# Expert up-projection (u stage): three split products summed in one PSUM bank, Gelu straight from PSUM on the scalar engine, double-buffered hidden write-out

A Trainium2 kernel in raw Bass, reviewed for correctness before it was run.

## The reference

~~~python
import jax
import jax.numpy as jnp
from jax import lax
import numpy as np
D_MODEL = 2048
BATCH = 1
SEQ = 256
DEPTH = 1
DEC_BATCH = 1
DEC_SEQ = 32
PAST_LEN = 128
CHUNK = 64
D_CONV = 1024
CONV_WIDTH = 31
N_HEADS = 16
N_KV_HEADS = 4
HEAD_DIM = 64
GROUP = N_HEADS // N_KV_HEADS
D_ATTN = N_HEADS * HEAD_DIM
KV_DIM = N_KV_HEADS * HEAD_DIM
D_MIX = D_CONV + D_ATTN
IN_COLS = 2 * D_CONV + D_ATTN + 2 * KV_DIM
ROT_DIM = HEAD_DIM // 4
ROPE_THETA = 500000.0
WINDOW = 128
WINDOW_CHUNKS = WINDOW // CHUNK
N_MEM = 256
MEM_HEADS = 4
MEM_HEAD_DIM = 128
D_MEM = MEM_HEADS * MEM_HEAD_DIM
PEER_HEADS = 8
N_KEYS = 128
N_EXPERTS = N_KEYS * N_KEYS
PEER_DK = 256
PEER_TOPK = 16
PEER_BLOCK = 256
EPS = 1e-6
NEG = -1e30
kernel_name = "hymba_conformer_swa_peer_stream_step"
def rmsnorm(x, g):
    xf = x.astype(jnp.float32)
    y = xf * lax.rsqrt(jnp.mean(xf * xf, axis=-1, keepdims=True) + EPS)
    return (y * g.astype(jnp.float32)).astype(x.dtype)
def layernorm(x, g, b):
    xf = x.astype(jnp.float32)
    mu = jnp.mean(xf, axis=-1, keepdims=True)
    var = jnp.mean(jnp.square(xf - mu), axis=-1, keepdims=True)
    y = (xf - mu) * lax.rsqrt(var + EPS) * g.astype(jnp.float32) + b.astype(jnp.float32)
    return y.astype(x.dtype)
def partial_rope(x, pos):
    half = ROT_DIM // 2
    inv_freq = jnp.power(jnp.float32(ROPE_THETA), -(2.0 * jnp.arange(half, dtype=jnp.float32)) / ROT_DIM)
    ang = pos.astype(jnp.float32)[:, None] * inv_freq[None, :]
    cos = jnp.cos(ang)[None, :, None, :]
    sin = jnp.sin(ang)[None, :, None, :]
    xr = x[..., :ROT_DIM].astype(jnp.float32)
    x1, x2 = xr[..., :half], xr[..., half:]
    rot = jnp.concatenate([x1 * cos - x2 * sin, x2 * cos + x1 * sin], axis=-1).astype(x.dtype)
    return jnp.concatenate([rot, x[..., ROT_DIM:]], axis=-1)
def sink_gqa_attention(q, k, v, sinks, mask):
    lead = q.shape[:-3]
    tq, hd = q.shape[-3], q.shape[-1]
    qg = q.reshape(lead + (tq, N_KV_HEADS, GROUP, hd))
    s = jnp.einsum('...qkgd,...skd->...kgqs', qg, k).astype(jnp.float32) * (hd ** -0.5)
    if mask is not None:
        s = jnp.where(mask, s, NEG)
    sink = jnp.broadcast_to(sinks.astype(jnp.float32).reshape(N_KV_HEADS, GROUP, 1, 1), s.shape[:-1] + (1,))
    p = jax.nn.softmax(jnp.concatenate([s, sink], axis=-1), axis=-1)[..., :-1]
    o = jnp.einsum('...kgqs,...skd->...qkgd', p.astype(v.dtype), v)
    return o.reshape(lead + (tq, N_HEADS, hd))
def swa_prompt(q, k, v, sinks):
    b, t = q.shape[:2]
    nc = t // CHUNK
    qc = q.reshape(b, nc, CHUNK, N_HEADS, HEAD_DIM)
    def band(a):
        ac = a.reshape(b, nc, CHUNK, N_KV_HEADS, HEAD_DIM)
        ap = jnp.pad(ac, ((0, 0), (WINDOW_CHUNKS, 0), (0, 0), (0, 0), (0, 0)))
        return jnp.concatenate([ap[:, j:j + nc] for j in range(WINDOW_CHUNKS + 1)], axis=2)
    kb, vb = band(k), band(v)
    offs = jnp.repeat(jnp.arange(WINDOW_CHUNKS + 1) - WINDOW_CHUNKS, CHUNK)
    key_chunk = jnp.arange(nc)[:, None] + offs[None, :]
    mask = (key_chunk >= 0)[None, :, None, None, None, :]
    o = sink_gqa_attention(qc, kb, vb, sinks, mask)
    return o.reshape(b, t, D_ATTN)
def conformer_conv(a, hist, dw_w, dw_b, ln_g, ln_b):
    glu = a[..., :D_CONV] * jax.nn.sigmoid(a[..., D_CONV:])
    xin = jnp.concatenate([hist.astype(glu.dtype), glu], axis=1)
    y = lax.conv_general_dilated(xin, dw_w[:, None, :].astype(xin.dtype), window_strides=(1,), padding='VALID',
                                 dimension_numbers=('NWC', 'WIO', 'NWC'), feature_group_count=D_CONV)
    y = jax.nn.silu(layernorm(y + dw_b, ln_g, ln_b))
    return y, xin[:, -(CONV_WIDTH - 1):]
def memory_kv(mem, norm_mem_g, w_ck, w_cv):
    b = mem.shape[0]
    mn = rmsnorm(mem, norm_mem_g)
    mk = (mn @ w_ck).reshape(b, -1, MEM_HEADS, MEM_HEAD_DIM)
    mv = (mn @ w_cv).reshape(b, -1, MEM_HEADS, MEM_HEAD_DIM)
    return mk, mv
def cross_attention(xn, mk, mv, w_cq, w_co):
    b, t = xn.shape[:2]
    q = (xn @ w_cq).reshape(b, t, MEM_HEADS, MEM_HEAD_DIM)
    s = jnp.einsum('bqhd,bshd->bhqs', q, mk).astype(jnp.float32) * (MEM_HEAD_DIM ** -0.5)
    p = jax.nn.softmax(s, axis=-1)
    o = jnp.einsum('bhqs,bshd->bqhd', p.astype(mv.dtype), mv).reshape(b, t, D_MEM)
    return o @ w_co
def peer_ffn(xn, w_q, sub_keys, u, v):
    b, t, d = xn.shape
    n = b * t
    xf = xn.reshape(n, d)
    q = (xf @ w_q).reshape(n, PEER_HEADS, 2, PEER_DK // 2)
    s = jnp.einsum('nhpd,hpkd->nhpk', q, sub_keys).astype(jnp.float32)
    sv, si = lax.top_k(s, PEER_TOPK)
    cand = (sv[:, :, 0, :, None] + sv[:, :, 1, None, :]).reshape(n, PEER_HEADS, PEER_TOPK * PEER_TOPK)
    cidx = (si[:, :, 0, :, None] * N_KEYS + si[:, :, 1, None, :]).reshape(n, PEER_HEADS, PEER_TOPK * PEER_TOPK)
    tv, tsel = lax.top_k(cand, PEER_TOPK)
    eidx = jnp.take_along_axis(cidx, tsel, axis=-1).reshape(n, PEER_HEADS * PEER_TOPK)
    g = jax.nn.softmax(tv, axis=-1).reshape(n, PEER_HEADS * PEER_TOPK).astype(xn.dtype)
    nb = -(-n // PEER_BLOCK)
    pad = nb * PEER_BLOCK - n
    xb = jnp.pad(xf, ((0, pad), (0, 0))).reshape(nb, PEER_BLOCK, d)
    ib = jnp.pad(eidx, ((0, pad), (0, 0))).reshape(nb, PEER_BLOCK, PEER_HEADS * PEER_TOPK)
    gb = jnp.pad(g, ((0, pad), (0, 0))).reshape(nb, PEER_BLOCK, PEER_HEADS * PEER_TOPK)
    def expert_block(args):
        xt, it, gt = args
        act = jax.nn.gelu(jnp.einsum('nd,ned->ne', xt, u[it]), approximate=False) * gt
        return jnp.einsum('ne,ned->nd', act, v[it])
    y = lax.map(expert_block, (xb, ib, gb)).reshape(nb * PEER_BLOCK, d)[:n]
    return y.reshape(b, t, d)
def layer_forward(h, pos, conv_hist, swa_k_hist, swa_v_hist, mem_k, mem_v,
                  norm_mix_g, w_in, conv_dw_w, conv_dw_b, conv_ln_g, conv_ln_b, swa_sinks, w_out,
                  norm_cross_g, w_cq, w_co, norm_ffn_g, peer_wq, peer_subkeys, peer_u, peer_v):
    b, t = h.shape[:2]
    xn = rmsnorm(h, norm_mix_g)
    proj = xn @ w_in
    c0 = 2 * D_CONV
    a = proj[..., :c0]
    q = partial_rope(proj[..., c0:c0 + D_ATTN].reshape(b, t, N_HEADS, HEAD_DIM), pos)
    k = partial_rope(proj[..., c0 + D_ATTN:c0 + D_ATTN + KV_DIM].reshape(b, t, N_KV_HEADS, HEAD_DIM), pos)
    v = proj[..., c0 + D_ATTN + KV_DIM:].reshape(b, t, N_KV_HEADS, HEAD_DIM)
    if conv_hist is None:
        conv_hist = jnp.zeros((b, CONV_WIDTH - 1, D_CONV), dtype=a.dtype)
    conv_out, new_conv = conformer_conv(a, conv_hist, conv_dw_w, conv_dw_b, conv_ln_g, conv_ln_b)
    if swa_k_hist is None:
        attn_out = swa_prompt(q, k, v, swa_sinks)
        new_k, new_v = k[:, -WINDOW:], v[:, -WINDOW:]
    else:
        k_all = jnp.concatenate([swa_k_hist.astype(k.dtype), k], axis=1)
        v_all = jnp.concatenate([swa_v_hist.astype(v.dtype), v], axis=1)
        attn_out = sink_gqa_attention(q, k_all, v_all, swa_sinks, None).reshape(b, t, D_ATTN)
        new_k, new_v = k_all[:, -WINDOW:], v_all[:, -WINDOW:]
    h = h + jnp.concatenate([conv_out, attn_out], axis=-1) @ w_out
    h = h + cross_attention(rmsnorm(h, norm_cross_g), mem_k, mem_v, w_cq, w_co)
    h = h + peer_ffn(rmsnorm(h, norm_ffn_g), peer_wq, peer_subkeys, peer_u, peer_v)
    return h, new_conv, new_k, new_v
def setup_inputs(seed: int = 0) -> dict:
    key = jax.random.key(seed)
    ks = jax.random.split(key, 32)
    def nrm(k, shape, scale):
        return jax.random.normal(k, shape, jnp.float32) * scale
    def gain(k, shape):
        return 1.0 + 0.01 * jax.random.normal(k, shape, jnp.float32)
    return {
        "x_prompt": nrm(ks[0], (BATCH, SEQ, D_MODEL), 1.0),
        "x_sample": nrm(ks[1], (DEC_BATCH, DEC_SEQ, D_MODEL), 1.0),
        "mem_prompt": nrm(ks[2], (BATCH, N_MEM, D_MODEL), 1.0),
        "cache_conv": nrm(ks[3], (DEPTH, DEC_BATCH, CONV_WIDTH - 1, D_CONV), 0.5),
        "cache_swa_k": nrm(ks[4], (DEPTH, DEC_BATCH, WINDOW, N_KV_HEADS, HEAD_DIM), 1.0),
        "cache_swa_v": nrm(ks[5], (DEPTH, DEC_BATCH, WINDOW, N_KV_HEADS, HEAD_DIM), 1.0),
        "cache_mem_k": nrm(ks[6], (DEPTH, DEC_BATCH, N_MEM, MEM_HEADS, MEM_HEAD_DIM), 1.0),
        "cache_mem_v": nrm(ks[7], (DEPTH, DEC_BATCH, N_MEM, MEM_HEADS, MEM_HEAD_DIM), 1.0),
        "norm_mix_g": gain(ks[8], (DEPTH, D_MODEL)),
        "w_in": nrm(ks[9], (DEPTH, D_MODEL, IN_COLS), D_MODEL ** -0.5),
        "conv_dw_w": nrm(ks[10], (DEPTH, CONV_WIDTH, D_CONV), CONV_WIDTH ** -0.5),
        "conv_dw_b": nrm(ks[11], (DEPTH, D_CONV), 0.01),
        "conv_ln_g": gain(ks[12], (DEPTH, D_CONV)),
        "conv_ln_b": nrm(ks[13], (DEPTH, D_CONV), 0.01),
        "swa_sinks": nrm(ks[14], (DEPTH, N_HEADS), 0.5),
        "w_out": nrm(ks[15], (DEPTH, D_MIX, D_MODEL), D_MIX ** -0.5),
        "norm_cross_g": gain(ks[16], (DEPTH, D_MODEL)),
        "norm_mem_g": gain(ks[17], (DEPTH, D_MODEL)),
        "w_cq": nrm(ks[18], (DEPTH, D_MODEL, D_MEM), D_MODEL ** -0.5),
        "w_ck": nrm(ks[19], (DEPTH, D_MODEL, D_MEM), D_MODEL ** -0.5),
        "w_cv": nrm(ks[20], (DEPTH, D_MODEL, D_MEM), D_MODEL ** -0.5),
        "w_co": nrm(ks[21], (DEPTH, D_MEM, D_MODEL), D_MEM ** -0.5),
        "norm_ffn_g": gain(ks[22], (DEPTH, D_MODEL)),
        "peer_wq": nrm(ks[23], (DEPTH, D_MODEL, PEER_HEADS * PEER_DK), D_MODEL ** -0.5),
        "peer_subkeys": nrm(ks[24], (DEPTH, PEER_HEADS, 2, N_KEYS, PEER_DK // 2), (PEER_DK // 2) ** -0.5),
        "peer_u": nrm(ks[25], (DEPTH, N_EXPERTS, D_MODEL), D_MODEL ** -0.5),
        "peer_v": nrm(ks[26], (DEPTH, N_EXPERTS, D_MODEL), PEER_HEADS ** -0.5),
        "norm_final_g": gain(ks[27], (D_MODEL,)),
    }
def reference(x_prompt, x_sample, mem_prompt, cache_conv, cache_swa_k, cache_swa_v, cache_mem_k, cache_mem_v,
              norm_mix_g, w_in, conv_dw_w, conv_dw_b, conv_ln_g, conv_ln_b, swa_sinks, w_out,
              norm_cross_g, norm_mem_g, w_cq, w_ck, w_cv, w_co,
              norm_ffn_g, peer_wq, peer_subkeys, peer_u, peer_v, norm_final_g):
    pos_p = jnp.arange(x_prompt.shape[1], dtype=jnp.int32)
    pos_s = PAST_LEN + jnp.arange(x_sample.shape[1], dtype=jnp.int32)
    hp, hs = x_prompt, x_sample
    conv_p, k_p, v_p, mk_p, mv_p = [], [], [], [], []
    conv_s, k_s, v_s = [], [], []
    for l in range(DEPTH):
        lw = (norm_mix_g[l], w_in[l], conv_dw_w[l], conv_dw_b[l], conv_ln_g[l], conv_ln_b[l], swa_sinks[l], w_out[l],
              norm_cross_g[l], w_cq[l], w_co[l], norm_ffn_g[l], peer_wq[l], peer_subkeys[l], peer_u[l], peer_v[l])
        mk, mv = memory_kv(mem_prompt, norm_mem_g[l], w_ck[l], w_cv[l])
        hp, c_new, k_new, v_new = layer_forward(hp, pos_p, None, None, None, mk, mv, *lw)
        conv_p.append(c_new)
        k_p.append(k_new)
        v_p.append(v_new)
        mk_p.append(mk)
        mv_p.append(mv)
        hs, c_new, k_new, v_new = layer_forward(hs, pos_s, cache_conv[l], cache_swa_k[l], cache_swa_v[l],
                                                cache_mem_k[l], cache_mem_v[l], *lw)
        conv_s.append(c_new)
        k_s.append(k_new)
        v_s.append(v_new)
    y_prompt = rmsnorm(hp, norm_final_g)
    y_sample = rmsnorm(hs, norm_final_g)
    return (y_prompt, y_sample, jnp.stack(conv_p), jnp.stack(k_p), jnp.stack(v_p), jnp.stack(mk_p), jnp.stack(mv_p),
            jnp.stack(conv_s), jnp.stack(k_s), jnp.stack(v_s))
_drawn_inputs = setup_inputs
def setup_inputs(seed=0):
    import zlib
    import numpy as np
    out = dict(_drawn_inputs(seed))
    spreads = {}
    factors = {'norm_mix_g': 4.559,
     'conv_dw_b': 3.139,
     'conv_ln_g': 4.309,
     'conv_ln_b': 4.744,
     'swa_sinks': 64.0,
     'norm_cross_g': 8.0,
     'norm_mem_g': 5.651,
     'norm_ffn_g': 18.333,
     'norm_final_g': 31.669}
    for name, (base, spread) in spreads.items():
        noise = np.random.default_rng([zlib.crc32(name.encode()), seed]).standard_normal(out[name].shape)
        drawn = base * np.exp(spread * noise) if base else spread * noise
        out[name] = jnp.asarray(drawn.astype(out[name].dtype))
    for name, factor in factors.items():
        out[name] = (out[name] * factor).astype(out[name].dtype)
    return out
~~~

## The kernel before

This version passed the check below.

Parts that the change does not touch are left out, as marked.

~~~python
from contextlib import ExitStack, contextmanager
import concourse.bass as bass
import numpy as np
from concourse import mybir
F32 = mybir.dt.float32
F32R = mybir.dt.float32r
U32 = mybir.dt.uint32
ALU = mybir.AluOpType
ACT = mybir.ActivationFunctionType
AX = mybir.AxisListType
ds = bass.ds
P = 128
D = 2048
DT = D // P
NP_, NS = 256, 32
N = NP_ + NS
MEM = 256
CONV = 1024
CT = CONV // P
TAPS = 31
HIST = TAPS - 1
XW = HIST + NP_ + HIST + NS
YW = XW - HIST
S0 = HIST + NP_
HD = 64
CHUNK = 64
WINDOW = 128
PAST = 128
MH = 4
K16 = 16
NKEYS = 128
EPS = 1e-6
LOWEST = -3.0e38
ROT = 16
THETA = 500000.0
GLU0, VKQ0, MEM0, OUT0, CQ0, CO0, PQ0, U0, V0 = 0, 16, 28, 36, 52, 56, 60, 76, 204
SLOTS = V0 + 128
RAW = 4
AHEAD = 2
MEM_K0, MEM_STEP = 0, 4
MEM_PARTS = 8 * DT // MEM_STEP
MEM_TWICE = 12
CONV_VKQ = 3
LN_K0 = 6
SILU_K = {13: (0, 4), 15: (4, 8)}
CONV_HI_K = {14: (0, 2), 16: (2, 4), 17: (4, 6), 18: (6, 8)}
ROPE = (0, 2, 3, 4, 5, 1, 6, 7, 8, 9)
ROPE_EARLY = 5
RSTD = (1, 0, 0, 1, 0)
XROW_IT, HST_IT = 29, 30
NA = 32
NU = NP_ - NA
UNITS, HEADS = 18, 8
GROUP = P // NA
GROUPS = HEADS // GROUP
PICKS_A = GROUPS * K16
SAMPLE_UNIT, SAMPLE_PAIR = 16, 8
PAIR_ORDER = (0, 1, 4, 2, 5, 3, 6, 7, 8)
PICKS = 32
DC = D // 512
PQ_PARTS = {3: (0, 0), 4: (0, 1), 5: (1, 0), 6: (1, 1), 8: (2, 0), 9: (2, 1), 10: (3, 0), 11: (3, 1), 14: (8, 0)}
PQ_TOP, PQ_EXP, PQ_GATES = {6: 0, 11: 1}, {7: 0, 12: 1}, {7: 0, 12: 1}
PQ_PACK = {9: 0, 14: 1}
PQ_SUMS = {12: 8, 13: 8}
PARTS = {4: (8, 1), 8: (9, 0), 12: (9, 1), 16: (4, 0), 20: (4, 1), 24: (5, 0), 28: (5, 1), 31: (10, 0), 35: (10, 1), 38: (11, 0),
         42: (11, 1), 45: (6, 0), 49: (6, 1), 52: (7, 0), 56: (7, 1), 60: (12, 0), 64: (12, 1), 68: (13, 0), 73: (13, 1),
         77: (14, 0), 81: (14, 1), 85: (15, 0), 90: (15, 1), 95: (16, 0), 99: (16, 1), 103: (17, 0), 107: (17, 1)}
TOP = {12: 4, 28: 2, 42: 5, 56: 3, 73: 6, 90: 7, 107: 8}
EXP = {n + 1: p for n, p in TOP.items()}
GATES = {n + 2: p for n, p in TOP.items()}
PACK = {32: 2, 60: 3}
SUM_UNITS = ((1, 1), (1, 2), (1, 3), (0, 1), (1, 4), (1, 5), (0, 2), (0, 3), (1, 6), (1, 7), (0, 4), (0, 5), (0, 6), (0, 7))
SUMS = {1: 6, 2: 6, 3: 4, 5: 6, 6: 5, 7: 5, 15: 5, 17: 5, 19: 6, 31: 4, 32: 4, 33: 4, 36: 4, 37: 4, 39: 4, 40: 4, 41: 4,
        46: 4, 47: 4, 48: 4, 51: 4, 53: 4, 54: 4, 55: 4, 57: 4, 59: 5, 61: 5, 62: 6, 63: 5, 65: 5, 66: 6,
        76: 4, 78: 4, 79: 4, 80: 4, 82: 4, 84: 4, 86: 4, 88: 4, 93: 8, 94: 8, 96: 8, 98: 8}
DOT_SLOTS = list(range(10, 71, 4)) + [78, 82, 86, 90] + list(range(92, 116, 2))
A_DOTS = {n: g for g, n in enumerate(DOT_SLOTS)}
A_GELUS = {24: 0, 40: 1, 56: 2, 72: 3, 92: 4, 100: 5, 108: 6, 116: 7}
A_CHUNK = 4
WRITES = ((1, 0), (1, 1), (1, 2), (1, 3), (0, 0), (0, 1), (1, 4), (1, 5), (0, 2), (0, 3), (1, 6), (1, 7), (0, 4), (0, 5), (0, 6), (0, 7))
A_PICKS = {(1, 2): {2: 0, 4: 1}, (1, 3): {8: 2}, (0, 0): {8: 3}, (0, 1): {0: 4, 12: 5}, (1, 4): {0: 6, 4: 7}, (1, 5): {0: 8, 6: 9},
           (0, 2): {0: 10, 6: 11}, (0, 3): {0: 12, 6: 13}, (1, 6): {0: 14, 6: 15}, (1, 7): {0: 16, 8: 17}, (0, 4): {2: 18, 10: 19},
           (0, 5): {4: 20}, (0, 6): {0: 21, 4: 22, 9: 23, 13: 24}, (0, 7): {0: 25, 3: 26, 8: 27, 13: 28}}
A_CELLS = {(0, 1): 0, (1, 5): 1, (0, 3): 2, (1, 7): 3, (0, 5): 4}
V_DOTS = {2 * n: n for n in range(PICKS)}
V_GELU = 2 * PICKS
V_ADDS = {V_GELU + 1 + 13 * n // 8: n for n in range(PICKS)}
BLK = 8
NBLK = 128 // BLK
C_ID, C_ONE, C_IOTA, C_ROT, C_COS, C_SIN, C_TOK = 0, 128, 256, 384, 512, 800, 1088
C_W = 1091
Q_GMIX, Q_GCROSS, Q_GMEM, Q_GFFN, Q_GFIN, Q_CW, Q_CB, Q_LG, Q_LB, Q_SINK = 0, 16, 32, 48, 64, 80, 328, 336, 344, 352
Q_W = 364
class Own:
# ... lines 95 to 99 left out
    def wait(self, back=0):
        self.eng.wait_ge(self.sem, self.it + self.n - back)
    @contextmanager
    def loop(self, i, start, end, per):
# ... lines 104 to 129 left out
def build(nc, dr):
    swa, cross = swa_units(), cross_units()
    ctx = ExitStack()
    with ctx:
        def sb(where, name, shape, dt=F32):
            return where.enter_context(nc.sbuf_tensor(name, shape, dt))
        def sem(name):
            return ctx.enter_context(nc.semaphore(name))
# ... lines 138 to 200 left out
        with u:
# ... lines 202 to 224 left out
            sb(u, "over_ah", [P, 8 * NA])
            v12 = sb(u, "v12", [P, 2, K16])
            i12 = sb(u, "i12", [P, 2, K16], U32)
            i12f = sb(u, "i12f", [P, 2, K16])
            cand = sb(u, "cand", [P, K16, K16])
            tsel = sb(u, "tsel", [P, K16], U32)
            tab = sb(u, "tab", [P, 2, K16], U32)
            eqb = sb(u, "eqb", [P, 2, K16, K16])
            sb(u, "over_sun", [P, 272])
            with ExitStack() as o:
                xn = sb(o, "xn", [P, DT, NP_])
            sb(u, "over_al0", [P, 960])
            hsum = sb(u, "hsum", [P, 2, 2, NU])
            with ExitStack() as o:
                ring_a1 = sb(o, "ring_a1", [P, D])
            with ExitStack() as o:
                xs4 = sb(o, "xs4", [P, DT, P // NS, NS])
            with ExitStack() as o:
                hst = sb(o, "hst", [P, D])
        ring_a = (ring_a0, ring_a1)
        v = ExitStack()
        with v:
            sb(v, "over_ring", [P, 3 * D])
            hin, hin_a = sb(v, "hin", [P, BLK, NU]), sb(v, "hin_a", [P, BLK, NA])
            gin = sb(v, "gin", [P, BLK, NP_])
# ... lines 250 to 252 left out
        acc = ctx.enter_context(nc.psum_tensor("acc", [P, 4, 512], F32))
        mis = ctx.enter_context(nc.psum_tensor("mis", [P, 4, 512], F32))
# ... lines 255 to 291 left out
        eidx_ready, xs_ready, xrow_turned, xrow_out = sem("eidx_ready"), sem("xs_ready"), sem("xrow_turned"), sem("xrow_out")
        pick_in = [sem("pick_in0"), sem("pick_in1")]
        dot_done, sgelu_done, sact_ready, vsum_done = sem("dot_done"), sem("sgelu_done"), sem("sact_ready"), sem("vsum_done")
        hst_turned, hst_copied, hst_out, hst_in = sem("hst_turned"), sem("hst_copied"), sem("hst_out"), sem("hst_in")
        res_turned, part_in, part_sum = sem("res_turned"), sem("part_in"), sem("part_sum")
        routed, exp_done = sem("routed"), sem("exp_done")
        zeroed, zero_out, cells_ready = sem("zeroed"), sem("zero_out"), sem("cells_ready")
        xn_ready, xn_free, sums_ready = sem("xn_ready"), sem("xn_free"), sem("sums_ready")
        xs4_ready, own_ready, packed_in = sem("xs4_ready"), sem("own_ready"), sem("packed_in")
        pick_a_in = [sem("pick_a_in0"), sem("pick_a_in1")]
        dot_a_done, gelu_a_done, h_a_out = sem("dot_a_done"), sem("gelu_a_done"), sem("h_a_out")
        scattered = [sem("scattered0"), sem("scattered1")]
        half_out, gelu_done, h_out = sem("half_out"), sem("gelu_done"), sem("h_out")
        hg_in, prod_done, ah_done, act_ready = sem("hg_in"), sem("prod_done"), sem("ah_done"), sem("act_ready")
        pv_done, fin_in = sem("pv_done"), sem("fin_in")
        fin_sq, fin_sum, fin_root, y_ready, ys_ready = sem("fin_sq"), sem("fin_sum"), sem("fin_root"), sem("y_ready"), sem("ys_ready")
        ys_out = sem("ys_out")
        out_done = sem("out_done")
        def slot_no(base, i, s, stride=4):
            return base + stride * i + s
        def mem_step(part):
            return part // 2 if part < 2 * MEM_TWICE else part - MEM_TWICE
        def swa_scores(k, un):
            lo, t0, g = un["lo"], un["t0"], un["g"]
            rows = slice(lo, lo + HD)
# ... lines 317 to 346 left out
        SWA = dict(units=swa, sems=sw, scores=swa_scores, value=swa_value, result=swa_result, scale=HD ** -0.5)
        CROSS = dict(units=cross, sems=cr, scores=cross_scores, value=cross_value, result=cross_result, scale=P ** -0.5)
        block = ctx.enter_context(nc.Block())
        @block.sync
        def _(sp):
# ... lines 352 to 360 left out
            def stream(name, base, start, n_iters):
                with sp.Fori(start, n_iters) as i:
                    for s in range(4):
                        sp.wait_ge(slot_used, slot_no(base, i, s) - RAW + 1)
                        sp.dma_start(raw[:, s], dr[name][4 * i + s]).then_inc(raw_in[s], 16)
            stream("w_mix", GLU0, 1, 5)
# ... lines 367 to 391 left out
            for n in range(120, 128):
                sp.wait_ge(slot_used, U0 + n - RAW + 1)
                sp.dma_start(raw[:, n % 4], dr["u"][n]).then_inc(raw_in[n % 4], 16)
                if n == 121:
                    sp.wait_ge(h_out, 32)
                    sp.wait_ge(routed, 1)
                    sp.wait_ge(h_a_out, 16 * PICKS_A)
# ... lines 399 to 408 left out
            def v_iteration(i, last):
                for s in range(16):
                    b = 2 * i + s // 8
                    sp.wait_ge(slot_used, slot_no(V0, i, s, 16) - RAW + 1)
                    sp.dma_start(raw[:, s % 4], dr["v"][16 * i + s]).then_inc(raw_in[s % 4], 16)
                    if last and s >= 8:
                        continue
                    if s % 8 == 2:
                        sp.wait_ge(prod_done, b + 1)
                        if s > 8:
                            sp.wait_ge(h_out, 16 * 32)
                    if s % 8 in (2, 3):
                        load_hidden(b + 1, s % 8 - 2)
# ... lines 422 to 438 left out
        def _(act):
            def hi_next(base, i, s, stride=4):
                n = s + AHEAD
                act.wait_ge(raw_in[n % 4], 16 * (base // 4 + (stride // 4) * i + n // 4 + 1))
                act.activation(wh[:, n % 4], raw[:, n % 4], ACT.Copy).then_inc(hi_done, 1)
            def split(dst, src, gain):
                act.activation(dst, src, ACT.Copy, scale=gain).then_inc(split_hi, 1)
            def one(ap):
                return ap.rearrange("p a n -> p (a n)")
# ... lines 448 to 453 left out
            for t in range(DT):
                if t % 4 == 0:
                    act.wait_ge(x_in[t // 4], 16)
                if t == 4:
                    act.wait_ge(raw_in[0], 16)
                    act.activation(wh[:, 0], raw[:, 0], ACT.Copy).then_inc(hi_done, 1)
                split(xh[:, t, :], hT[:, t, :], par[:, Q_GMIX + t:Q_GMIX + t + 1])
            act.wait_ge(raw_in[1], 16)
            act.activation(wh[:, 1], raw[:, 1], ACT.Copy).then_inc(hi_done, 1)
            def glu_iteration(i, first=False, last=False):
                for s in range(4):
                    if not (last and s >= 4 - AHEAD):
                        hi_next(GLU0, i, s)
                    if last:
                        for t in range(4 * s, 4 * s + 4):
                            act.activation(xg[:, t, :], hT[:, t, :], ACT.Copy, scale=par[:, Q_GMIX + t:Q_GMIX + t + 1]).then_inc(xg_ready, 1)
                    if first and s == 0:
                        act.wait_ge(eps_ready, 1)
# ... lines 472 to 489 left out
            for n, (bank, ln, tiles) in enumerate(((0, P, (0, 2)), (1, P, (2, 3)), (2, CHUNK, (3, 4)), (3, NS, (4, 5)))):
                act.wait_ge(vt_done, 1 + n)
                nt = tiles[1] - tiles[0]
                act.activation(vtok[0:ln, tiles[0]:tiles[1], :],
                               mis[0:ln, bank, 0:256 * nt].rearrange("p (t c) -> p t c", t=nt), ACT.Copy).then_inc(vt_out, 1)
            def attention(A, hooks):
                S, units, n = A["sems"], A["units"], len(A["units"])
                for k in range(n + 4):
                    if k in hooks:
                        hooks[k]()
                    if 0 <= k - 3 < n:
# ... lines 501 to 504 left out
                        R = un["rows"]
# ... lines 506 to 509 left out
                    if 0 <= k - 4 < n:
                        act.wait_ge(S["value"], k - 3)
                        dh, _, src = A["result"](units[k - 4])
                        act.activation(dh, src, ACT.Copy).then_inc(S["valhi"], 1)
                    if k < n:
                        un, r = units[k], k % 2
                        R = un["rows"]
# ... lines 517 to 531 left out
            def ln_rootf():
                act.wait_ge(ln_var, 1)
                act.activation(root[:], acc[:, 1, 0:N], ACT.Sqrt, bias=eps[:, 0:1], scale=1.0 / CONV).then_inc(ln_root, 1)
            def conv_silu(t0, t1):
                act.wait_ge(ln_scaled, 1)
# ... lines 537 to 539 left out
            def conv_hi(t0, t1):
                for t in range(t0, t1):
                    act.wait_ge(silu_done, t + 1)
                    act.activation(xh[:, t, :], y[:, t, :], ACT.Copy).then_inc(split_hi, 1)
            def mem_root():
                norm_root(1, acc[:, 1], mem_stat, 1, MEM)
# ... lines 546 to 552 left out
            with act.Fori(0, 4) as i:
                for s in range(4):
                    hi_next(OUT0, i, s)
                    act.wait_ge(acc_free, slot_no(OUT0, i, s) + 5)
                    split(one(bh[:, ds(4 * i + s, 1), :]), one(hT[:, ds(4 * i + s, 1), :]), par[:, ds(Q_GCROSS + 4 * i + s, 1)])
            for s in range(4):
# ... lines 559 to 561 left out
                if s >= 2:
                    h = s - 2
                    act.wait_ge(vt_done, 5 + h)
                    act.activation(mvtok[:, :, 2 * P * h:2 * P * h + 2 * P], mis[:, h, :].rearrange("p (m c) -> p m c", m=2),
                                   ACT.Copy).then_inc(vt_out, 1)
            attention(CROSS, {})
            for s in range(4):
# ... lines 569 to 587 left out
            def normal_hi():
                for j in range(DT):
                    if j % 4 == 0:
# ... lines 591 to 593 left out
                        else:
                            act.wait_ge(slot_used, U0)
                    split(xh[:, j, 0:NU], xn[:, j, 0:NU], par[:, Q_GFFN + j:Q_GFFN + j + 1])
            def pq_scores(i, s):
# ... lines 598 to 600 left out
                act.activation(stok[:, h:2 * HEADS:HEADS, s % 2, :], mis[:, s % 2, 0:2 * P].rearrange("p (t c) -> p t c", t=2), ACT.Copy)
                act.activation(stok[rows, SAMPLE_UNIT + h // 4, s % 2, :], mis[rows, s % 2, 2 * P:3 * P], ACT.Copy).then_inc(pq_out, 1)
            def softmax_exp(pair):
                act.wait_ge(top_ready, PAIR_ORDER.index(pair) + 1)
                act.activation(gij[:, 0, 2 * pair:2 * pair + 2, :], gij[:, 0, 2 * pair:2 * pair + 2, :], ACT.Exp).then_inc(exp_done, 1)
            def pack_rows(pair):
                act.wait_ge(own_ready, pair + 1)
                for h in (2 * pair, 2 * pair + 1):
                    q, a = h % GROUP, h // GROUP
                    act.dma_start(packed[NA * q:NA * q + NA, :, a, :], own_rows[P - NA:P, :, h, :]).then_inc(packed_in, 16)
            for i in range(4):
                pq(i, i == 0)
            def gelu_of(it_before):
                act.wait_ge(acc_free, slot_no(U0, it_before, 3) + 5)
                act.activation(hbg[:, 4:8, :], hbg[:, 0:4, :], ACT.Gelu).then_inc(gelu_done, 1)
                act.wait_ge(gelu_done, it_before + 2)
                act.dma_start(dr["h"][it_before], hbg[:, 4:8, :]).then_inc(h_out, 16)
            def u_iteration(it, gelu=True, hook=None):
                for s in range(4):
                    hi_next(U0, it, s)
                    if s == 0 and gelu:
                        if not (isinstance(it, int) and it == 1):
                            act.wait_ge(h_out, 16 * (it - 1))
                        gelu_of(it - 1)
                    if hook:
                        hook(4 * it + s)
                    if s % 2 == 1:
                        half_evac(2 * it + s // 2)
            def half_evac(q):
                act.wait_ge(slot_used, U0 + 2 * q + 2)
                if q >= 2:
                    act.wait_ge(acc_free, U0 + 2 * q + 2)
                c = 2 * (q % 2)
                act.activation(hsum[:, q % 2], acc[:, c:c + 2, NU:2 * NU], ACT.Copy).then_inc(half_out, 1)
            act.sem_inc(gelu_done, 1)
            def row_evac(to, c, count):
                if c == 0:
                    act.wait_ge(xrow_turned, count)
                act.activation(to[:, 512 * c:512 * c + 512], mis[:, c, :], ACT.Copy).then_inc(xrow_out, 1)
            def hst_evac(s):
                if s == 0:
                    act.wait_ge(hst_turned, 1)
                act.activation(hst[0:NS, 512 * s:512 * s + 512], mis[0:NS, s, :], ACT.Copy).then_inc(hst_copied, 1)
            def four_times(count):
                act.wait_ge(xs_ready, count)
                act.activation(xs4[:], bcast(xs[:], P // NS, 2), ACT.Copy).then_inc(xs4_ready, 1)
            def gelu_a(c):
                at = slice(A_CHUNK * c, A_CHUNK * c + A_CHUNK)
                act.wait_ge(dot_a_done, A_CHUNK * c + A_CHUNK)
                act.activation(hs_a[:, 1, at], hs_a[:, 0, at], ACT.Gelu).then_inc(gelu_a_done, 1)
            def u_hook(n):
                if n in A_GELUS:
                    gelu_a(A_GELUS[n])
# ... lines 654 to 657 left out
                if n in PACK:
                    pack_rows(PACK[n])
                if n == 1:
                    four_times(1)
                if n == 4 * XROW_IT - 1:
                    four_times(2)
                if 3 <= n < 7:
                    row_evac(xrow_a, n - 3, 1)
                if n // 4 == XROW_IT:
                    row_evac(xrow, n % 4, 2)
                if n // 4 == HST_IT:
                    hst_evac(n % 4)
            u_iteration(0, gelu=False, hook=u_hook)
            for it in range(1, 31):
                u_iteration(it, hook=u_hook)
                if it == HST_IT:
                    act.wait_ge(hst_copied, 4)
                    act.dma_start(dr["hst"], hst[0:NS, :]).then_inc(hst_out, 16)
            def act_hi(b, r):
                act.wait_ge(prod_done, b + 1)
                act.activation(ah[:, r], gin[:], ACT.Copy).then_inc(ah_done, 1)
            u_iteration(31, hook=lambda n: act_hi(0, 0) if n == 4 * 31 + 2 else None)
            act.wait_ge(h_out, 16 * 31)
            gelu_of(31)
            def v_iteration(i, last, hook=None):
                for s in range(16):
                    if not (last and s >= 16 - AHEAD):
                        hi_next(V0, i, s, 16)
                    if s % 8 == 4 and not (last and s > 8):
                        act.wait_ge(h_out, 16 * 32)
                        act_hi(2 * i + s // 8 + 1, (s // 8 + 1) % 2)
                    if hook:
                        hook(s)
            def pick_gelu(s):
                if s == V_GELU % 16:
                    act.wait_ge(dot_done, PICKS)
                    act.activation(hs[:, 1, :], hs[:, 0, :], ACT.Gelu).then_inc(sgelu_done, 1)
            with act.Fori(0, V_GELU // 16) as i:
                v_iteration(i, False)
# ... lines 697 to 714 left out
        def _(dve):
            own = Own(dve, dve_own)
            def lo_next(base, i, s, stride=4):
                n = s + AHEAD
                dve.wait_ge(hi_done, slot_no(base, i, s, stride) + AHEAD + 1)
                dve.tensor_tensor(wl[:, n % 4], raw[:, n % 4], wh[:, n % 4].bitcast(F32), ALU.subtract).then_inc(lo_done, 1)
            def slot_ready(base, i, s, stride=4):
                dve.wait_ge(slot_used, slot_no(base, i, s, stride) + 1)
            def split(dst, src, gain, hi, count):
                dve.wait_ge(split_hi, count)
# ... lines 725 to 743 left out
            dve.wait_ge(par_in, 16)
            dve.tensor_scalar(negsink[:], sinks, -1.0, None, ALU.mult).then_inc(sinks_ready, 1)
            for t in range(DT):
                if t == 4:
                    dve.wait_ge(hi_done, 1)
                    dve.tensor_tensor(wl[:, 0], raw[:, 0], wh[:, 0].bitcast(F32), ALU.subtract).then_inc(lo_done, 1)
                split(xl[:, t, :], hT[:, t, :], par[:, Q_GMIX + t:Q_GMIX + t + 1], xh[:, t, :], t + 1)
            dve.wait_ge(hi_done, 2)
            dve.tensor_tensor(wl[:, 1], raw[:, 1], wh[:, 1].bitcast(F32), ALU.subtract).then_inc(lo_done, 1)
            def conv(ct, first, n0, n1):
                for n in range(n0, n1):
# ... lines 755 to 770 left out
                    else:
                        own.done(dve.scalar_tensor_tensor(cacc[:, a, :], x, w, cacc[:, a, :], ALU.mult, ALU.add))
            def glu_iteration(i, with_conv, first=False, last=False):
                for s in range(4):
                    if not (last and s >= 4 - AHEAD):
# ... lines 776 to 779 left out
                    if s % 2 == 0:
                        if not (first and s == 0):
                            dve.wait_ge(sig_done, 2 * i + s // 2)
                        dve.tensor_tensor(gsb[:, 0, :], acc[:, s, 0:N], rstd[:, 1, :], ALU.mult).then_inc(gate_done, 1)
                        dve.wait_ge(gate_done, 2 * i + s // 2 + 1)
                        dve.sem_inc(acc_free, 1)
                    else:
                        dve.wait_ge(sgr_done, 2 * i + s // 2 + 1)
                        ct = 2 * i + s // 2
                        dve.tensor_tensor(one(glu[:, ds(ct, 1), HIST:HIST + NP_]), acc[:, s, 0:NP_], gsb[:, 2, 0:NP_], ALU.mult)
                        dve.tensor_tensor(one(glu[:, ds(ct, 1), HIST + S0:XW]), acc[:, s, NP_:N], gsb[:, 2, NP_:N], ALU.mult).then_inc(acc_free, 1)
                    if with_conv:
                        conv(i - 1, i == 1, 8 * s, 8 * s + 8)
# ... lines 793 to 803 left out
            def vkq(n):
                s = n % 4
                slot_ready(VKQ0, 0, n)
                if n < 4:
                    dve.tensor_tensor(kvT[:, s, :], acc[:, s, 0:N], rstd[:, 1, :], ALU.mult).then_inc(acc_free, 1)
                else:
                    for dst, src, r in q_parts(n - 4, acc[:, s, 0:N], rstd[:, 1, :]):
# ... lines 811 to 838 left out
            def attention(A, hooks):
                S, units, n = A["sems"], A["units"], len(A["units"])
                for k in range(n + 4):
# ... lines 842 to 847 left out
                    if k < n:
# ... lines 849 to 862 left out
                        else:
                            dve.tensor_scalar(small[0:R, r, 2:2 + m], small[0:R, r, 0:m], -A["scale"], None, ALU.mult).then_inc(S["negmax"], 1)
                    if 0 <= k - 1 < n:
                        un, r = units[k - 1], (k - 1) % 2
# ... lines 867 to 878 left out
            def ln_center():
                dve.wait_ge(ln_stat, 1)
                dve.tensor_scalar(sqt[:], acc[:, 0, 0:N], 1.0 / CONV, None, ALU.mult).then_inc(ln_mean, 1)
                dve.wait_ge(ln_mean, 1)
                dve.tensor_tensor(y[:], y[:], bcast(sqt[:], CT, 1), ALU.subtract).then_inc(ln_mean, 1)
# ... lines 884 to 889 left out
            def conv_lo(t0, t1):
                for t in range(t0, t1):
                    dve.wait_ge(split_hi, DT + t + 1)
                    dve.tensor_tensor(xl[:, t, :], y[:, t, :], xh[:, t, :].bitcast(F32), ALU.subtract).then_inc(split_lo, 1)
            dve.wait_ge(rope_done, ROPE_EARLY)
            def early(k):
# ... lines 896 to 904 left out
            def mem_evac(m):
                slot_ready(MEM0, 0, m)
                dve.tensor_tensor(mkvT[:, m, :], acc[:, 2 + m % 2, 0:MEM], rstd[:, 0, 0:MEM], ALU.mult).then_inc(acc_free, 1)
            def out_lo(n):
                lo_next(OUT0, 0, n - AHEAD)
# ... lines 910 to 912 left out
            with dve.Fori(0, 4) as i:
                for s in range(4):
                    lo_next(OUT0, i, s)
                    slot_ready(OUT0, i, s)
                    t = one(hT[:, ds(4 * i + s, 1), :])
                    dve.tensor_tensor(t, t, acc[:, s, 0:N], ALU.add).then_inc(acc_free, 1)
                    dve.wait_ge(acc_free, slot_no(OUT0, i, s) + 5)
                    split(one(bl[:, ds(4 * i + s, 1), :]), t, par[:, ds(Q_GCROSS + 4 * i + s, 1)],
                          one(bh[:, ds(4 * i + s, 1), :]), DT + CT + 4 * i + s + 1)
            for s in range(4):
# ... lines 923 to 925 left out
                slot_ready(CQ0, 0, s)
                dve.tensor_tensor(qcT[:, s, :], acc[:, s, 0:N], rstd[:, 0, :], ALU.mult).then_inc(acc_free, 1)
            attention(CROSS, {})
            for s in range(4):
                lo_next(CO0, 0, s)
                for m in range(4 * s, 4 * s + 4):
                    if m % 4 < 3:
                        dve.wait_ge(co_done, 3 * s + m % 4 + 1)
                    else:
                        slot_ready(CO0, 0, s)
                    dve.tensor_tensor(hT[:, m, :], hT[:, m, :], acc[:, m % 4, 0:N], ALU.add).then_inc(co_free, 1)
                    dve.wait_ge(co_free, m + 1)
                    split(xl[:, m, :], hT[:, m, :], par[:, Q_GFFN + m:Q_GFFN + m + 1], xh[:, m, :], 2 * DT + CT + m + 1)
                dve.wait_ge(co_free, 4 * s + 4)
                dve.sem_inc(acc_free, 1)
            def pq(i, first):
                for s in range(4):
# ... lines 943 to 948 left out
                    if not (first and s < 2):
                        dve.wait_ge(pq_score, 4 * i + s - 1)
                    dve.tensor_tensor(qp[:, s % 2, :], acc[:, s, 0:N], rstd[:, 1, :], ALU.mult).then_inc(acc_free, 1)
                    first_heads(4 * i + s)
            def normal_lo():
# ... lines 954 to 959 left out
            def route(un, part):
                S = [stok[:, un, j, :] for j in range(2)]
# ... lines 962 to 985 left out
                    waited(0)
                    if lo_ == 0:
                        own.done(dve.match_replace(flat, best, flat, LOWEST))
                        waited(0)
                own.done(dve.tensor_scalar(tab[:, 0, :], tsel[:], 4, None, ALU.logical_shift_right))
                own.done(dve.tensor_scalar(tab[:, 1, :], tsel[:], 15, None, ALU.bitwise_and))
                waited(0)
                own.done(dve.tensor_tensor(eqb[:], bcast(tab[:], K16, 3), bcast(bcast(iota16, K16, 1), 2, 1), ALU.is_equal))
                waited(0)
                own.done(dve.tensor_tensor(eqb[:], eqb[:], bcast(i12f[:], K16, 2), ALU.mult))
                waited(0)
                own.done(dve.tensor_reduce(gij[:, 1:3, un, :], eqb[:], AX.X, ALU.add))
            def u_evac(q):
                slot_ready(U0, 0, 2 * q + 1)
                if q % 2 == 0:
                    dve.wait_ge(gelu_done, q // 2 + 1)
                dve.wait_ge(half_out, q + 1)
                c = 2 * (q % 2)
                dve.tensor_tensor(hbg[:, c:c + 2, :], acc[:, c:c + 2, 0:NU], hsum[:, q % 2], ALU.add).then_inc(acc_free, 2)
            def softmax_top(pair):
                two = slice(2 * pair, 2 * pair + 2)
                own.wait(0)
                dve.tensor_tensor(gij[:, 0, two, :], tv[:, two, :], bcast(tv[:, two, 0], K16, 2), ALU.subtract).then_inc(top_ready, 1)
            def softmax_gates(pair):
                gates = gij[:, 0, 2 * pair:2 * pair + 2, :]
                dve.wait_ge(exp_done, PAIR_ORDER.index(pair) + 1)
                own.done(dve.tensor_reduce(den[:], gates, AX.X, ALU.add))
                own.wait(0)
                own.done(dve.reciprocal(den[:], den[:]))
                own.wait(0)
                own.done(dve.tensor_tensor(gates, gates, bcast(den[:], K16, 2), ALU.mult))
# ... lines 1017 to 1047 left out
            def own_x():
                dve.tensor_tensor(xs[:], xn[:, :, NU:NP_], bcast(par[:, Q_GFFN:Q_GFFN + DT], NA, 2), ALU.mult).then_inc(xs_ready, 1)
            def sample_rows():
                dve.wait_ge(xrow_turned, 1)
# ... lines 1052 to 1101 left out
                if n in GATES:
                    gates_and_cells(GATES[n])
                sums(SUMS.get(n, 0))
                if n in A_DOTS:
                    own_dot(A_DOTS[n])
                if n == 4 * XROW_IT - 2:
                    sample_rows()
            for i in range(4):
                pq(i, i == 0)
            for n in range(124):
                lo_next(U0, n // 4, n % 4)
                u_extras(n)
                if n % 2 == 1:
                    u_evac(n // 2)
            def product(b):
                dve.wait_ge(hg_in, 80 * (b + 1))
                dve.tensor_tensor(gin[:, :, 0:NU], hin[:], gin[:, :, 0:NU], ALU.mult)
                dve.tensor_tensor(gin[:, :, NU:NP_], hin_a[:], gin[:, :, NU:NP_], ALU.mult).then_inc(prod_done, 1)
            def act_lo(b, r):
                dve.wait_ge(ah_done, b + 1)
                dve.tensor_tensor(al[:, r], gin[:], ah[:, r].bitcast(F32), ALU.subtract).then_inc(act_ready, 1)
            def pick_add(g):
                dve.wait_ge(pick_in[g % 2], 16 * ((PICKS + g) // 2 + 1))
                if g == 0:
                    dve.wait_ge(sgelu_done, 1)
                    dve.tensor_tensor(asp[:], hs[:, 1, :], gsp[:], ALU.mult).then_inc(sact_ready, 1)
                    dve.wait_ge(sact_ready, 1)
                    dve.tensor_scalar(xrow[:], ring[:, 0, :], asp[:, 0:1], None, ALU.mult).then_inc(vsum_done, 1)
                    return
                dve.wait_ge(vsum_done, g)
# ... lines 1132 to 1169 left out
                    if k in V_DOTS:
                        pick_dot(V_DOTS[k])
                    if k in V_ADDS:
                        pick_add(V_ADDS[k])
                    if last and 6 <= s < 11:
                        sample_sum(s - 6)
            for s in range(4):
                lo_next(U0, 31, s)
                if s == 1:
                    product(0)
                if s == 3:
                    act_lo(0, 0)
                if s % 2 == 1:
                    u_evac(62 + s // 2)
            for i in range(NBLK // 2):
                v_iteration(i, i == NBLK // 2 - 1)
            dve.wait_ge(part_sum, 5)
            final_rstd(2, NS)
            dve.wait_ge(fin_in, 16)
            dve.scalar_tensor_tensor(xrow[0:NS, :], xrow[0:NS, :], srstd[0:NS, 2:3], gfb[0:NS, :], ALU.mult, ALU.mult).then_inc(ys_ready, 1)
            for n, t in enumerate((1, 0)):
                dve.wait_ge(fin_sq, DC * n + DC)
                dve.tensor_reduce(ssq[:, 12 + t:13 + t], ssq[:, DC * t:DC * t + DC], AX.X, ALU.add).then_inc(fin_sum, 1)
                dve.wait_ge(fin_sum, n + 1)
                final_rstd(t, P)
                for c in range(DC):
# ... lines 1196 to 1198 left out
        def _(pe):
            def product(out, w, mh, ml, n, before=None, freed=None):
                wr, blocks = w
                for j in range(n):
# ... lines 1203 to 1210 left out
                return ins
            def slot(base, i, s, mh, ml, cols=N, before=None, stride=4, freed=None):
                g = slot_no(base, i, s, stride)
                pe.wait_ge(lo_done, g + 1)
                pe.wait_ge(acc_free, g + 1)
                product(acc[:, s % 4, 0:cols], (s % 4, lambda j: j), lambda j: mh[:, j, 0:cols], lambda j: ml[:, j, 0:cols],
                        DT, before, freed).then_inc(slot_used, 1)
            def u_slot(i, s, first=False):
                g = slot_no(U0, i, s)
                pe.wait_ge(lo_done, g + 1)
                pe.wait_ge(acc_free, g + 1)
                for j in range(DT):
                    if first:
                        pe.wait_ge(split_lo, 3 * DT + CT + j + 1)
                    pe.matmul(acc[:, s, 0:2 * NU].rearrange("p (a n) -> p a n", a=2), wh[:, s, j, :], xhl[:, :, j, 0:NU], start=(j == 0), stop=False)
                    ins = pe.matmul(acc[:, s, 0:NU], wl[:, s, j, :], xh[:, j, 0:NU], start=False, stop=(j == DT - 1))
                ins.then_inc(slot_used, 1)
            def squares(n0, bank, cols):
                for c in range(8):
                    n = n0 + c
                    pe.wait_ge(sq_done, n + 1)
                    for j in range(2):
                        ins = pe.matmul(mis[:, bank, 0:cols], ones, sqb[:, n % 2, j, 0:cols], start=(c == 0 and j == 0), stop=(c == 7 and j == 1))
                    ins.then_inc(sq_used, 1)
            slot(GLU0, 0, 0, xh, xl, before=lambda j: pe.wait_ge(split_lo, j + 1))
            pe.wait_ge(const_in, 16)
            squares(0, 2, N)
# ... lines 1238 to 1280 left out
            def attention(A, hooks, fill):
                S, units, n = A["sems"], A["units"], len(A["units"])
                for k in range(n + 3):
# ... lines 1284 to 1293 left out
                    if 0 <= k - 2 < n:
                        un, r = units[k - 2], (k - 2) % 3
                        R = un["rows"]
# ... lines 1297 to 1315 left out
            def ln_sum():
                pe.wait_ge(rstd_done, 2)
                pe.wait_ge(ln_added, 1)
                pe.matmul(acc[:, 0, 0:N], ones, sqsum[:], start=True, stop=True).then_inc(ln_stat, 1)
            def ln_varf():
                pe.wait_ge(ln_added, 2)
# ... lines 1322 to 1346 left out
            def total(bank):
                pe.matmul(mis[:, bank, 0:N], ones, sqsum[:], start=True, stop=True).then_inc(stat_done, 1)
            pe.wait_ge(split_lo, 2 * DT + CT)
            for s in range(4):
# ... lines 1351 to 1646 left out
def kernel(x_prompt, x_sample, mem_prompt, cache_conv, cache_swa_k, cache_swa_v, cache_mem_k, cache_mem_v,
# ... lines 1648 to 1690 left out
    dr = {n: nc.dram_tensor("in_" + n, x.shape, F32, kind="ExternalInput").ap() for n, x in host.items()}
    for n, shape in outs.items():
        dr[n] = nc.dram_tensor("out_" + n, shape, F32, kind="ExternalOutput").ap()
    dr["h"] = nc.dram_tensor("h", (32, P, 4, NU), F32, kind="Internal").ap()
    dr["ha"] = nc.dram_tensor("h_own", (P, NKEYS, NA), F32, kind="Internal").ap()
    dr["hst"] = nc.dram_tensor("hst_rows", (NS, D), F32, kind="Internal").ap()
    dr["G"] = nc.dram_tensor("G", (NBLK, P, BLK, NP_), F32, kind="Internal").ap()
# ... lines 1698 to 1711 left out
~~~

## The change

The u stage used to keep the `wh`·`xl` product in a second half of each PSUM bank, copy it out through `hsum`, add it on the vector engine and apply Gelu in a further pass. Now all three split products accumulate in the same `NU` columns, and the scalar engine applies Gelu directly from PSUM for two slots at a time. This takes the evacuation off the vector engine and removes `hsum`, `half_out` and `gelu_done`. The two halves of `hbg` become alternating output buffers, so the store of one iteration can overlap the Gelu of the next.

~~~diff
--- before.py
+++ after.py
@@ -233,9 +233,9 @@
             sb(u, "over_sun", [P, 272])
             with ExitStack() as o:
                 xn = sb(o, "xn", [P, DT, NP_])
             sb(u, "over_al0", [P, 960])
-            hsum = sb(u, "hsum", [P, 2, 2, NU])
+            sb(u, "over_al1", [P, 4 * NU])
             with ExitStack() as o:
                 ring_a1 = sb(o, "ring_a1", [P, D])
             with ExitStack() as o:
                 xs4 = sb(o, "xs4", [P, DT, P // NS, NS])
@@ -300,9 +300,9 @@
         xs4_ready, own_ready, packed_in = sem("xs4_ready"), sem("own_ready"), sem("packed_in")
         pick_a_in = [sem("pick_a_in0"), sem("pick_a_in1")]
         dot_a_done, gelu_a_done, h_a_out = sem("dot_a_done"), sem("gelu_a_done"), sem("h_a_out")
         scattered = [sem("scattered0"), sem("scattered1")]
-        half_out, gelu_done, h_out = sem("half_out"), sem("gelu_done"), sem("h_out")
+        h_out = sem("h_out")
         hg_in, prod_done, ah_done, act_ready = sem("hg_in"), sem("prod_done"), sem("ah_done"), sem("act_ready")
         pv_done, fin_in = sem("pv_done"), sem("fin_in")
         fin_sq, fin_sum, fin_root, y_ready, ys_ready = sem("fin_sq"), sem("fin_sum"), sem("fin_root"), sem("y_ready"), sem("ys_ready")
         ys_out = sem("ys_out")
@@ -609,31 +609,26 @@
                     q, a = h % GROUP, h // GROUP
                     act.dma_start(packed[NA * q:NA * q + NA, :, a, :], own_rows[P - NA:P, :, h, :]).then_inc(packed_in, 16)
             for i in range(4):
                 pq(i, i == 0)
-            def gelu_of(it_before):
-                act.wait_ge(acc_free, slot_no(U0, it_before, 3) + 5)
-                act.activation(hbg[:, 4:8, :], hbg[:, 0:4, :], ACT.Gelu).then_inc(gelu_done, 1)
-                act.wait_ge(gelu_done, it_before + 2)
-                act.dma_start(dr["h"][it_before], hbg[:, 4:8, :]).then_inc(h_out, 16)
-            def u_iteration(it, gelu=True, hook=None):
+            def u_iteration(it, hook=None):
                 for s in range(4):
                     hi_next(U0, it, s)
-                    if s == 0 and gelu:
-                        if not (isinstance(it, int) and it == 1):
-                            act.wait_ge(h_out, 16 * (it - 1))
-                        gelu_of(it - 1)
                     if hook:
                         hook(4 * it + s)
                     if s % 2 == 1:
-                        half_evac(2 * it + s // 2)
-            def half_evac(q):
+                        u_evac(2 * it + s // 2)
+            def u_evac(q):
+                it, c = q // 2, 2 * (q % 2)
                 act.wait_ge(slot_used, U0 + 2 * q + 2)
-                if q >= 2:
-                    act.wait_ge(acc_free, U0 + 2 * q + 2)
-                c = 2 * (q % 2)
-                act.activation(hsum[:, q % 2], acc[:, c:c + 2, NU:2 * NU], ACT.Copy).then_inc(half_out, 1)
-            act.sem_inc(gelu_done, 1)
+                act.wait_ge(acc_free, U0 + 2 * q + 4)
+                if c == 0 and it >= 2:
+                    act.wait_ge(h_out, 16 * (it - 1))
+                to = 4 * (it % 2)
+                act.activation(hbg[:, to + c:to + c + 2, :], acc[:, c:c + 2, 0:NU], ACT.Gelu).then_inc(acc_free, 2)
+                if c == 2:
+                    act.wait_ge(acc_free, U0 + 2 * q + 6)
+                    act.dma_start(dr["h"][it], hbg[:, to:to + 4, :]).then_inc(h_out, 16)
             def row_evac(to, c, count):
                 if c == 0:
                     act.wait_ge(xrow_turned, count)
                 act.activation(to[:, 512 * c:512 * c + 512], mis[:, c, :], ACT.Copy).then_inc(xrow_out, 1)
@@ -666,9 +661,9 @@
                 if n // 4 == XROW_IT:
                     row_evac(xrow, n % 4, 2)
                 if n // 4 == HST_IT:
                     hst_evac(n % 4)
-            u_iteration(0, gelu=False, hook=u_hook)
+            u_iteration(0, hook=u_hook)
             for it in range(1, 31):
                 u_iteration(it, hook=u_hook)
                 if it == HST_IT:
                     act.wait_ge(hst_copied, 4)
@@ -676,10 +671,8 @@
             def act_hi(b, r):
                 act.wait_ge(prod_done, b + 1)
                 act.activation(ah[:, r], gin[:], ACT.Copy).then_inc(ah_done, 1)
             u_iteration(31, hook=lambda n: act_hi(0, 0) if n == 4 * 31 + 2 else None)
-            act.wait_ge(h_out, 16 * 31)
-            gelu_of(31)
             def v_iteration(i, last, hook=None):
                 for s in range(16):
                     if not (last and s >= 16 - AHEAD):
                         hi_next(V0, i, s, 16)
@@ -994,15 +987,8 @@
                 waited(0)
                 own.done(dve.tensor_tensor(eqb[:], eqb[:], bcast(i12f[:], K16, 2), ALU.mult))
                 waited(0)
                 own.done(dve.tensor_reduce(gij[:, 1:3, un, :], eqb[:], AX.X, ALU.add))
-            def u_evac(q):
-                slot_ready(U0, 0, 2 * q + 1)
-                if q % 2 == 0:
-                    dve.wait_ge(gelu_done, q // 2 + 1)
-                dve.wait_ge(half_out, q + 1)
-                c = 2 * (q % 2)
-                dve.tensor_tensor(hbg[:, c:c + 2, :], acc[:, c:c + 2, 0:NU], hsum[:, q % 2], ALU.add).then_inc(acc_free, 2)
             def softmax_top(pair):
                 two = slice(2 * pair, 2 * pair + 2)
                 own.wait(0)
                 dve.tensor_tensor(gij[:, 0, two, :], tv[:, two, :], bcast(tv[:, two, 0], K16, 2), ALU.subtract).then_inc(top_ready, 1)
@@ -1110,10 +1096,8 @@
                 pq(i, i == 0)
             for n in range(124):
                 lo_next(U0, n // 4, n % 4)
                 u_extras(n)
-                if n % 2 == 1:
-                    u_evac(n // 2)
             def product(b):
                 dve.wait_ge(hg_in, 80 * (b + 1))
                 dve.tensor_tensor(gin[:, :, 0:NU], hin[:], gin[:, :, 0:NU], ALU.mult)
                 dve.tensor_tensor(gin[:, :, NU:NP_], hin_a[:], gin[:, :, NU:NP_], ALU.mult).then_inc(prod_done, 1)
@@ -1178,10 +1162,8 @@
                 if s == 1:
                     product(0)
                 if s == 3:
                     act_lo(0, 0)
-                if s % 2 == 1:
-                    u_evac(62 + s // 2)
             for i in range(NBLK // 2):
                 v_iteration(i, i == NBLK // 2 - 1)
             dve.wait_ge(part_sum, 5)
             final_rstd(2, NS)
@@ -1221,9 +1203,10 @@
                 pe.wait_ge(acc_free, g + 1)
                 for j in range(DT):
                     if first:
                         pe.wait_ge(split_lo, 3 * DT + CT + j + 1)
-                    pe.matmul(acc[:, s, 0:2 * NU].rearrange("p (a n) -> p a n", a=2), wh[:, s, j, :], xhl[:, :, j, 0:NU], start=(j == 0), stop=False)
+                    pe.matmul(acc[:, s, 0:NU], wh[:, s, j, :], xh[:, j, 0:NU], start=(j == 0), stop=False)
+                    pe.matmul(acc[:, s, 0:NU], wh[:, s, j, :], xl[:, j, 0:NU], start=False, stop=False)
                     ins = pe.matmul(acc[:, s, 0:NU], wl[:, s, j, :], xh[:, j, 0:NU], start=False, stop=(j == DT - 1))
                 ins.then_inc(slot_used, 1)
             def squares(n0, bank, cols):
                 for c in range(8):
~~~

## The check

The check is the build for the chip, then a run in the instruction-level simulator with its race detector on. The run must end, and the outputs must be finite and agree with the reference within bounds. The ways it can end:

A. it passes
B. a data race: two accesses to the same memory (SBUF, PSUM or DRAM) that nothing orders, a PSUM bank conflict among them
C. a semaphore race: a wait that different increments can meet, or an increment or clear that is not ordered with a wait and can change what the wait sees
D. deadlock or hang: instructions wait on each other for ever, whether the build finds the cycle, the simulator stops, or the run times out
E. NaN or inf turns up in an output or on the way
F. wrong values: finite, but they differ from the reference by more than the check allows
G. a read of memory that was never written or still holds another tile's data, or an access out of bounds
H. the build refuses the kernel: no space, an operand or instruction that the hardware rules do not allow, or a check of the builder such as low-precision accumulation
I. the chip stops the program with an error

## The review, before the run

**PSUM `acc`.** PE writes bank `s` for slot g = 76 + n after `pe.wait_ge(acc_free, g + 1)`. ACT reads banks c and c+1 after `act.wait_ge(slot_used, U0 + 2 * q + 2)`, which means both slots are done. It then adds 2, giving U0+2q+6. Slot 2q+4 needs U0+2q+5, so the bank is not rewritten early. The last pair, q=63, leaves U0+132 = V0+4, the same total as before. Safe.

**`acc_free` changes writer from DVE to ACT.** `act.wait_ge(acc_free, U0 + 2 * q + 4)` at q=0 asks for 80, the value after DVE's evacuation of slot 75. DVE's increments are therefore all in before ACT's first. Later trips wait on ACT's own previous increment, which also makes the first half of `hbg` complete before the store. The wait for U0+2q+6 covers the second half. Safe, and no cycle is visible: DVE's evacuation of slot 75 does not depend on u-stage ACT work in the code shown.

**DVE loses its waits on `slot_used` and `half_out`.** `lo_next` overwrites `wl[:, n % 4]`, last read by slot g-2. It waits for `hi_done` of slot g+2. That needs `raw_in`, and SP issued that load only after `slot_used` ≥ g-1. The order still holds. The same `hi_done` wait keeps DVE's extras behind ACT's hook of the previous trip.

**Matmul group.** `start` is set only at j=0 on the first product and `stop` on the last. All three cover columns 0:224, inside one bank. The sum has the same terms as before. Gelu's input and output are both [128, 2, 224].

**Layout.** `over_al1` is 4·224 = 896 floats, the size of the old `hsum`, so the later overlapped buffers do not move.

**`hbg` and `h_out`: the place that deserves the least trust.** ACT writes half `to = 4 * (it % 2)`, and a DMA reads that half into `dr["h"][it]`. Before rewriting it, ACT must know that store it-2 is finished. The guard is `if c == 0 and it >= 2: act.wait_ge(h_out, 16 * (it - 1))`.

Count at it=2. Stores 0 and 1 have both been issued, at the ends of iterations 0 and 1, and both increment the single `h_out`. The wait asks for 16 out of a possible 32. Nothing between the two issues waits for store 0, because the guard starts only at it=2. Increments of store 1 can therefore help meet a wait meant for store 0.

Every later trip has the same shape. `it` stores have been issued, the wait asks for `it - 1` of them, and more than one can be in flight. The Trainium skill's DMA page says that completion is not FIFO per issuing engine. It also says that two in-flight DMAs sharing a semaphore can satisfy a wait through the later one's partial completions, and it prescribes one semaphore per in-flight slot.

The old code used the same number safely. Its wait for 16·(it-1) came before store it-1 was issued, so exactly it-1 stores existed and the wait drained them all. The change moved the issue ahead of the wait and kept the count.

SP's `sp.wait_ge(h_out, 32)` at n == 121 inherits the problem, since stores are no longer serialised. The waits for `16 * 32` cover every store and remain sound.

Elsewhere the kernel gives several in-flight buffers their own semaphore: `raw_in[s]`, `x_in[t // 4]`, `pick_in`, `pick_a_in`. `h_out` now breaks that pattern. Two semaphores indexed by `it % 2` would repair it. In simulated time the older store has probably landed long before, so wrong values are unlikely. A detector that asks which increments could meet the wait should object. It might instead report the unguarded `hbg` overwrite as a data race.

Chances: A 0.10, B 0.11, C 0.73, D 0.02, E 0.005, F 0.015, G 0.01, H 0.01, I 0.00.

Forecast: C

## The result

The version failed with a semaphore race.

~~~text
SemaphoreRace: Activation (I-1454) waits for semaphore $214 h_out >= 16, which can be met by Activation (I-1428) (incremented it to 16) and also by Activation (I-1447) (incremented it to 32): on hardware the wait may pass after either.
~~~

## The repair

A later version passed the same check. Against the failing version:

~~~diff
--- before.py
+++ after.py
@@ -615,24 +615,24 @@
                     hi_next(U0, it, s)
                     if hook:
                         hook(4 * it + s)
                     if s % 2 == 1:
                         u_evac(2 * it + s // 2)
             def u_evac(q):
                 it, c = q // 2, 2 * (q % 2)
                 act.wait_ge(slot_used, U0 + 2 * q + 2)
                 act.wait_ge(acc_free, U0 + 2 * q + 4)
-                if c == 0 and it >= 2:
-                    act.wait_ge(h_out, 16 * (it - 1))
                 to = 4 * (it % 2)
                 act.activation(hbg[:, to + c:to + c + 2, :], acc[:, c:c + 2, 0:NU], ACT.Gelu).then_inc(acc_free, 2)
                 if c == 2:
                     act.wait_ge(acc_free, U0 + 2 * q + 6)
+                    if it:
+                        act.wait_ge(h_out, 16 * it)
                     act.dma_start(dr["h"][it], hbg[:, to:to + 4, :]).then_inc(h_out, 16)
             def row_evac(to, c, count):
                 if c == 0:
                     act.wait_ge(xrow_turned, count)
                 act.activation(to[:, 512 * c:512 * c + 512], mis[:, c, :], ACT.Copy).then_inc(xrow_out, 1)
             def hst_evac(s):
                 if s == 0:
                     act.wait_ge(hst_turned, 1)
                 act.activation(hst[0:NS, 512 * s:512 * s + 512], mis[0:NS, s, :], ACT.Copy).then_inc(hst_copied, 1)
~~~

## Which parts matter

Each of these was run through the same check:

- only the part of the repair at lines 624 to 625 (from `if c == 0 and it >= 2:`) of the failing version: failed with a data race ("RaceCondition: Single-core race (core 0) / WRITE(hbg) without proper synchronization with prior op READ(hbg) that updates h_out to 16, but this WRITE only waited on h_out >= 0. The prior op is SDMA packets on HWDGE queue of Activation (qActDynamicHW) engines 0,1,2,3,4,5,6,7,8,9,10,11,12,13,14,15 (#4 on engine 0). / Prior Instruction I-1428 : ACT DMACopy wait:S[acc_free]>=84 out=[dt.float32@h_set:[[896, 128], [1, 896]]] in=[dt.float32@hbg_set:[[1792, 128], [1, 896]]] queue=qActDynamicHW mode=Copy oob_is_err=True cce_op=AluOpType.bypass single_packet=False")
- only the part of the repair at lines 630 to 630 (from `act.dma_start(dr["h"][it], hbg[:, to:to + 4, :]).then_inc(h_out, 16)`) of the failing version: passed the check

## Why

**The fault.** ACT issues the store of iteration `it` with `act.dma_start(dr["h"][it], hbg[:, to:to + 4, :]).then_inc(h_out, 16)`. Two iterations later it writes the same half of `hbg`. The guard for that overwrite is `if c == 0 and it >= 2:` with `act.wait_ge(h_out, 16 * (it - 1))`.

**Order of events.** The `it` loop is unrolled, so the trips can be counted.

- Store 0 is issued at q=1, after `act.wait_ge(acc_free, U0 + 2 * q + 6)`. That threshold is 76 + 2 + 6 = 84, and the tool text of the first partial run shows I-1428 waiting for `acc_free` at 84. I-1428 is store 0.
- Store 1 is issued at q=3. No wait on `h_out` stands between the two issues. The message shows I-1447 taking the semaphore to 32, so it is store 1.
- The first trip of the guard is q=4, `it` = 2. It waits for 16 · (2 − 1) = 16, which is the "h_out >= 16" of I-1454.

At that point 32 increments have been issued and nothing orders store 0's increment from one DMA engine against store 1's from another. The wait is meant for store 0, but store 1 can help meet it. Later trips keep the pattern: `it` stores issued, `it - 1` asked for.

The earlier version used the same threshold soundly. There the wait came before `gelu_of(it - 1)` issued its store, so exactly `it - 1` stores existed and the wait drained them all. The change moved the issue ahead of the wait and kept the number.

**What the repair does.** The added lines `if it:` and `act.wait_ge(h_out, 16 * it)` stand directly before the issue of store `it`. Only stores 0 to `it - 1` have been issued by then, so 16 · `it` is every increment outstanding and can be met in one way only. At most one store is in flight.

The same wait also protects `hbg`. Store `it - 2` is known complete before store `it - 1` is issued, and that issue precedes iteration `it`'s Gelu in ACT's order. Store `it - 1` may still run beside that Gelu, because it reads the other half. This is a cure, not a way of quieting the check.

**What the runs decide.** The added wait alone, with the old guard kept, passed. The old guard is then redundant: at `it` = 2 it asks for 16, which ACT already waited for before issuing store 1.

Deleting the old guard alone failed with a data race on `hbg`. The write "only waited on h_out >= 0", because ACT then had no wait on `h_out` before overwriting what I-1428 reads. The deletion is tidying: it failed alone and passed together with the new wait.

**What is not settled.** The message names only ACT's wait. The runs do not show whether `sp.wait_ge(h_out, 32)` would also have been reported in the failing version. In the repaired one, 32 must be reached before store 2 is issued, so only stores 0 and 1 can meet that wait. A pair of semaphores indexed by `it % 2` was not run.

## On a chip

It could do harm on a chip, though no run on hardware is shown. The Trainium skill's DMA page says that each engine's completion increments separately and that two DMAs in flight on one semaphore can satisfy a wait before the older has landed; Gelu could then overwrite a half of `hbg` that a lagging engine is still reading for store `it - 2`, and wrong hidden values would go to `dr["h"]`. How often a store would lag by a whole iteration is not shown.

## The review in hindsight

The review was right in the letter, the line and the first failing trip. The deciding step was to count issues against the threshold: "Stores 0 and 1 have both been issued", and "The wait asks for 16 out of a possible 32." It then compared this with the old code, where the wait "came before store it-1 was issued". That comparison explains why an unchanged number became unsound.

The proposed repair follows the skill's rule but is brief and was not run: "Two semaphores indexed by `it % 2` would repair it." It does not say that `sp.wait_ge(h_out, 32)`, the waits for `16 * 32` and the guard's threshold would all have to be rewritten for two semaphores. One wait added just before the issue keeps the single semaphore and all the other waits, and the run of that part alone passed.

The chance of 0.11 for a data race was left on the thought that the detector "might instead report the unguarded `hbg` overwrite". The run without any guard produced that report; with the ambiguous guard in place, the semaphore race was what the check reported.

## What to carry to other kernels

When a change moves a DMA's issue ahead of a wait on the semaphore it increments, recount at that wait how many DMAs have been issued and how many the threshold asks for. If the first number is larger, a later DMA can help meet the wait, even when the threshold is the one that was sound before, unless an earlier wait had already reached that threshold before the later DMA was issued. Here a wait for every store already issued, placed just before the next issue, passed the check and left one store running beside the compute on the other buffer. The skill's DMA page gives the alternative of one semaphore per in-flight slot.
